# A change to a kernel

A Trainium2 kernel in Tile. Each change is traced through the code before it is run; then its result is given, and at the end why.

## The inputs

From the reference program:

~~~python
D_MODEL = 1024
BATCH = 1
SEQ = 256
DEPTH = 2
CHUNK = 64
N_MIXERS = 2
N_GLA_LAYERS = (DEPTH + 1) // 2
N_LRU_LAYERS = DEPTH // 2
EPS = 1e-6
GLA_HEADS = 4
GLA_DK = D_MODEL // 2 // GLA_HEADS
GLA_DV = D_MODEL // GLA_HEADS
GLA_QK = GLA_HEADS * GLA_DK
GLA_VD = GLA_HEADS * GLA_DV
GLA_GATE_RANK = 16
GLA_GATE_TAU = 16.0
GLA_IN = 2 * GLA_QK + 2 * GLA_VD + GLA_GATE_RANK
LRU_WIDTH = D_MODEL
LRU_BLOCKS = 4
LRU_BLOCK_W = LRU_WIDTH // LRU_BLOCKS
CONV_W = 4
LRU_C = 8.0
N_EXPERTS = 16
N_GROUPS = 4
EXPERTS_PER_GROUP = N_EXPERTS // N_GROUPS
TOP_K = 2
D_EXPERT = 512
kernel_name = "hybrid_gla_rglru_grouped_moe_adaln"
_drawn_inputs = setup_inputs
def setup_inputs(seed: int = 0) -> dict:
    key = jax.random.key(seed)
    ks = iter(jax.random.split(key, 40))
    f32 = jnp.float32
    def nrm(shape, scale):
        return jax.random.normal(next(ks), shape, f32) * scale
    def gain(shape):
        return 1.0 + nrm(shape, 0.05)
    D = D_MODEL
    p = {}
    p["x"] = nrm((BATCH, SEQ, D), 1.0)
    p["c"] = nrm((BATCH, D), 1.0)
    p["gla_w_in"] = nrm((N_GLA_LAYERS, D, GLA_IN), D ** -0.5)
    p["gla_w_gate_up"] = nrm((N_GLA_LAYERS, GLA_GATE_RANK, GLA_QK), GLA_GATE_RANK ** -0.5)
    p["gla_b_gate"] = nrm((N_GLA_LAYERS, GLA_QK), 0.1)
    p["gla_norm_g"] = gain((N_GLA_LAYERS, GLA_DV))
    p["gla_w_out"] = nrm((N_GLA_LAYERS, GLA_VD, D), GLA_VD ** -0.5)
    p["lru_w_in"] = nrm((N_LRU_LAYERS, D, 2 * LRU_WIDTH), D ** -0.5)
    p["lru_conv_w"] = nrm((N_LRU_LAYERS, CONV_W, LRU_WIDTH), CONV_W ** -0.5)
    p["lru_conv_b"] = nrm((N_LRU_LAYERS, LRU_WIDTH), 0.02)
    p["lru_w_r"] = nrm((N_LRU_LAYERS, LRU_BLOCKS, LRU_BLOCK_W, LRU_BLOCK_W), LRU_BLOCK_W ** -0.5)
    p["lru_b_r"] = nrm((N_LRU_LAYERS, LRU_BLOCKS, LRU_BLOCK_W), 0.02)
    p["lru_w_i"] = nrm((N_LRU_LAYERS, LRU_BLOCKS, LRU_BLOCK_W, LRU_BLOCK_W), LRU_BLOCK_W ** -0.5)
    p["lru_b_i"] = nrm((N_LRU_LAYERS, LRU_BLOCKS, LRU_BLOCK_W), 0.02)
    u = jax.random.uniform(next(ks), (N_LRU_LAYERS, LRU_WIDTH), f32, 0.9, 0.999)
    a_base = u ** (1.0 / LRU_C)
    p["lru_lambda"] = jnp.log(a_base) - jnp.log1p(-a_base)
    p["lru_w_out"] = nrm((N_LRU_LAYERS, LRU_WIDTH, D), LRU_WIDTH ** -0.5)
    p["router_w"] = nrm((D, N_EXPERTS), D ** -0.5)
    p["router_bias"] = nrm((N_EXPERTS,), 0.01)
    p["moe_w_gate"] = nrm((DEPTH, N_EXPERTS, D, D_EXPERT), D ** -0.5)
    p["moe_w_up"] = nrm((DEPTH, N_EXPERTS, D, D_EXPERT), D ** -0.5)
    p["moe_w_down"] = nrm((DEPTH, N_EXPERTS, D_EXPERT, D), D_EXPERT ** -0.5)
    p["norm_mix_g"] = gain((DEPTH, D))
    p["norm_ffn_g"] = gain((DEPTH, D))
    p["ada_w"] = nrm((DEPTH, D, 6 * D), 0.5 * D ** -0.5)
    p["ada_b"] = nrm((DEPTH, 6 * D), 0.02)
    p["final_norm_g"] = gain((D,))
    return p
def setup_inputs(seed=0):
    import zlib
    import numpy as np
    out = dict(_drawn_inputs(seed))
    spreads = {}
    factors = {'lru_conv_b': 2.69, 'lru_b_r': 64.0, 'lru_b_i': 8.0}
    for name, (base, spread) in spreads.items():
        noise = np.random.default_rng([zlib.crc32(name.encode()), seed]).standard_normal(out[name].shape)
        drawn = base * np.exp(spread * noise) if base else spread * noise
        out[name] = __import__('jax').numpy.asarray(drawn.astype(out[name].dtype))
    for name, factor in factors.items():
        out[name] = (out[name] * factor).astype(out[name].dtype)
    return out
~~~

## The kernel

This version passes the check below. Parts that the changes do not touch are left out, as marked.

~~~python
from contextlib import ExitStack
import concourse.bass as bass
import concourse.tile as tile
from concourse import mybir
from concourse.bass import ds
F32 = mybir.dt.float32
I32 = mybir.dt.int32
AF = mybir.ActivationFunctionType
OP = mybir.AluOpType
AX = mybir.AxisListType
PSUM = bass.MemoryType.PSUM
P = 128
D = 1024
S = 256
NM = S // P
DE = 512
NE = 16
# ... lines 18 to 21 left out
UNITS = [
# ... lines 23 to 33 left out
SLOTS = 15
class Stream:
    def __init__(self, pool, look):
        self.pool, self.look = pool, look
        self.fns, self.names, self.tiles = [], [], []
        self.at = 0
        self.also = {}
    def add(self, name, *fns):
# ... lines 42 to 50 left out
    def get(self, name):
        assert self.names[self.at] == name, (self.names[self.at], name)
        self.ahead(self.at + self.look)
        t = self.tiles[self.at]
        self.tiles[self.at] = None
        self.at += 1
        return t
def trunk(ctx, tc, I, out):
    nc = tc.nc
    V, A, G, T = nc.vector, nc.scalar, nc.gpsimd, nc.tensor
    cst = ctx.enter_context(tc.tile_pool(name="cst", bufs=1))
    ring = ctx.enter_context(tc.tile_pool(name="ring", bufs=SLOTS))
    wk = ctx.enter_context(tc.tile_pool(name="wk", bufs=1))
    sm = ctx.enter_context(tc.tile_pool(name="sm", bufs=2))
    pp = ctx.enter_context(tc.tile_pool(name="pp", bufs=8, space=PSUM))
    stream = Stream(ring, SLOTS - 4)
    def bank():
        return pp.tile([P, 512], F32, name="ps")
    def big(name):
        return ring.tile([P, 2048], F32, name="w")
    def mid(name):
        return wk.tile([P, 1024], F32, name="mid", tag="mid", bufs=3)
    def s2(name):
        return sm.tile([P, 512], F32, name="s2", tag="s2", bufs=6)
    x = cst.tile([P, NM, D], F32, name="x")
    cond = cst.tile([P, 8], F32, name="cond")
    nc.sync.dma_start(cond, I["c"].rearrange("b (p j) -> p (b j)", j=8))
    tab = cst.tile([P, 512], F32, name="tab")
    V.memset(tab, 0.0)
    B_GATE, ADA_B, NORM, FINAL, GLA_G = 16, 17, 41, 49, 51
# ... lines 81 to 88 left out
    ident = cst.tile([P, P], F32, name="ident")
    ones = cst.tile([P, P], F32, name="ones")
    after = cst.tile([P, P], F32, name="after")
# ... lines 92 to 98 left out
    V.tensor_scalar(ident, iot, pid, None, op0=OP.is_equal)
    V.tensor_scalar(strict, iot, pid, None, op0=OP.is_gt)
# ... lines 101 to 103 left out
    V.tensor_scalar(after, iot, pid, None, op0=OP.is_lt)
# ... lines 105 to 110 left out
    V.tensor_scalar(putab, utab, pid, None, op0=OP.add)
# ... lines 112 to 115 left out
    be, ce = bc[:, 0], bc[:, 1]
# ... lines 117 to 119 left out
        at = 0
# ... lines 121 to 145 left out
    ps = bank()
    T.matmul(ps[:, 0:NE], ones[0:1, :], rows, start=True, stop=True)
    V.tensor_copy(rb, ps[:, 0:NE])
    def ada_piece(l, col, hh):
        def f(t):
            nc.sync.dma_start(t.rearrange("p (j n) -> p j n", j=4),
                              I["ada_w"][l].rearrange("(p j) n -> p j n", j=8)[:, 4 * hh:4 * hh + 4, col:col + 512])
        return f
    def ada_pieces(l, which, hf):
        return [ada_piece(l, which * D + 512 * hf, hh) for hh in range(2)]
# ... lines 156 to 171 left out
    def moe_piece(l, name, kind, i, s):
        src = I[name][l]
        n, j = (512, 4) if name != "moe_w_down" else (256, 2)
        def f(t):
            if kind == "s":
                a = src[i, s * n:(s + 1) * n, :].rearrange("(p j) n -> p (j n)", j=j)
            else:
                if (l, 0) not in regs:
                    for r in range(ND):
                        regs[l, r] = nc.sync.value_load(order[l][0:1, r:r + 1], min_val=NS, max_val=NE - 1)
                a = src[ds(regs[l, i], 1), s * n:(s + 1) * n, :].rearrange("o (p j) n -> (o p) (j n)", j=j)
            nc.sync.dma_start(t, a)
        return f
    def moe_pieces(l, unit):
        return [moe_piece(l, name, kind, i, s) for name in ("moe_w_gate", "moe_w_up", "moe_w_down")
                for s in range(2) for kind, i, n in unit]
    lw_in = I["lru_w_in"][0]
    def plan(l, text):
        for n in text.split():
            if n[0] == "a":
                stream.add("a", *ada_pieces(l, int(n[1]), int(n[2])))
            elif n[0] == "A":
                stream.add("a", *ada_pieces(1, int(n[1]), int(n[2])))
            elif n[0] == "i":
                w = (gw_in, lw_in)[l]
                stream.add("i", k_piece(w, 0, int(n[1]) * 512), k_piece(w, 1, int(n[1]) * 512))
            elif n == "r":
                stream.add("r", gate_piece(I["lru_w_r"][0]), gate_piece(I["lru_w_i"][0]))
            elif n == "o":
                stream.add("o", *[row_piece(I[("gla_w_out", "lru_w_out")[l]][0], q) for q in range(4)])
            else:
                stream.add("u", *moe_pieces(l, UNITS[int(n[1])]))
    def load_x():
# ... lines 205 to 211 stand in the diff
        T.matmul(ps[:, 0:n], ident[:, r:r + 1].to_broadcast([P, P]), tab[:, 0:n], start=True, stop=True)
        d = s2("gain")
        A.copy(d[:, 0:n], ps[:, 0:n])
        return d[:, 0:n]
# ... lines 216 to 237 stand in the diff
                for j in range(4):
                    k = hh * 4 + j
                    if k:
                        V.scalar_tensor_tensor(acc, w[:, j], cond[:, k:k + 1], acc, op0=OP.mult, op1=OP.add)
# ... lines 242 to 258 stand in the diff
        ada(l, 3 * i + 2, g)
        return g
    def stats(m):
        ss = sm.tile([P, 2], F32, name="ss")
        junk = s2("junk")
        for hf in range(2):
            A.activation(junk, x[:, m, hf * 512:(hf + 1) * 512], AF.Square, scale=1.0 / 32.0,
                         accum_out=ss[:, hf:hf + 1])
        r = sm.tile([P, 1], F32, name="rstd")
        V.scalar_tensor_tensor(r, ss[:, 0:1], EPS, ss[:, 1:2], op0=OP.add, op1=OP.add)
        G.tensor_tensor(r, r, half[:, 0:1], op=OP.pow)
        return r
    def new_h():
        return wk.tile([P, NM, D], F32, name="h"), wk.tile([P, 8, S], F32, name="hT")
    def modulate(h, m, r, g, s):
        for hf in range(2):
            sl = slice(hf * 512, (hf + 1) * 512)
            V.scalar_tensor_tensor(h[:, m, sl], x[:, m, sl], r, g[:, sl], op0=OP.mult, op1=OP.mult)
            V.tensor_add(h[:, m, sl], h[:, m, sl], s[:, sl])
    def turn_h(h, hT, m):
        hv = h[:, m, :].rearrange("t (b p j) -> t b j p", b=2, j=4)
        for b in range(2):
            ps = bank()
            for j in range(4):
                T.transpose(ps[:, j * P:(j + 1) * P], hv[:, b, j, :], ident)
            (A.copy if b == 0 else V.tensor_copy)(
                hT[:, 4 * b:4 * b + 4, m * P:(m + 1) * P], ps.rearrange("p (j t) -> p j t", j=4))
    def norm_mod(g, s):
        h, hT = new_h()
        for m in range(NM):
# ... lines 289 to 295 stand in the diff
        R = route_begin()
        def part(m, hf):
            sl = slice(hf * 512, (hf + 1) * 512)
            ps = bank()
            for k in range(8):
                T.matmul(ps, yT[:, k, m * P:(m + 1) * P], w[k // 2][:, k % 2, sl], start=k == 0, stop=k == 7)
            tmp = s2("tmp")
            V.tensor_mul(tmp, ps, gate[:, sl])
            V.tensor_add(x[:, m, sl], x[:, m, sl], tmp)
# ... lines 305 to 320 stand in the diff
        return h, hT, R
    def tok_proj(hT, m, w):
        ps = bank()
        for k in range(8):
            T.matmul(ps, hT[:, k, m * P:(m + 1) * P], w[k // 4][:, k % 4, :], start=k == 0, stop=k == 7)
        return ps
    def get2():
        return [stream.get("i").rearrange("p (j n) -> p j n", j=4) for _ in range(2)]
    def gla(h, hT):
        ps = bank()
        for k in range(8):
            T.matmul(ps[0:16, 0:S], wa[:, k, :], hT[:, k, :], start=k == 0, stop=k == 7)
        alr = sm.tile([17, S], F32, name="alr", bufs=1)
        V.memset(alr, 1.0)
        V.tensor_copy(alr[0:16], ps[0:16, 0:S])
        v = big("v").rearrange("p (m n) -> p m n", m=2)
        la = mid("la").rearrange("p (m n) -> p m n", m=2)
        ed = mid("ed").rearrange("p (m n) -> p m n", m=2)
        w = get2()
        for m in range(NM):
            A.copy(v[:, m, 0:512], tok_proj(hT, m, w))
        fill()
        for m in range(NM):
            ps = bank()
            T.matmul(ps, alr[:, m * P:(m + 1) * P], tab[0:17], start=True, stop=True)
            A.activation(ed[:, m], ps, AF.Abs)
            A.activation(ed[:, m], ed[:, m], AF.Exp, scale=-1.0)
            A.activation(ed[:, m], ed[:, m], AF.Ln, bias=1.0)
            V.scalar_tensor_tensor(la[:, m], ps, 0.0, ed[:, m], op0=OP.min, op1=OP.subtract)
        w = get2()
        for m in range(NM):
            A.copy(v[:, m, 512:1024], tok_proj(hT, m, w))
        fill()
        psg = bank()
        for m in range(NM):
            ps = bank()
            T.matmul(ps, after, la[:, m], start=True, stop=True)
            A.activation(ed[:, m], ps, AF.Exp, scale=1.0 / 16.0)
            for hd in range(4):
                T.matmul(psg[:, hd * 4 + 2 * m:hd * 4 + 2 * m + 2], la[:, m, hd * P:(hd + 1) * P], chunk,
                         start=True, stop=True)
        gam = sm.tile([P, 16], F32, name="gam", bufs=1)
        A.activation(gam, psg[:, 0:16], AF.Exp, scale=1.0 / 16.0)
        kd = h.rearrange("p m (c n) -> p (m c) n", c=2)
        w = get2()
        for m in range(NM):
            ps = tok_proj(hT, m, w)
            for c in range(2):
                V.scalar_tensor_tensor(kd[:, 2 * m + c], ps, chunk[:, c:c + 1], ed[:, m], op0=OP.mult, op1=OP.mult)
        fill(2)
        qT = mid("qT").rearrange("p (h t) -> p h t", h=4)
        w = get2()
        for hd in range(4):
            ps = bank()
# ... lines 375 to 381 stand in the diff
            for h2 in range(2):
                ps = bank()
                for hh in range(2):
                    hd = 2 * h2 + hh
                    T.matmul(ps[:, hh * 256:(hh + 1) * 256], kd[:, c, hd * P:(hd + 1) * P],
                             v[:, c // 2, hd * 256:(hd + 1) * 256], start=True, stop=True)
                for hh in range(2):
                    hd = 2 * h2 + hh
                    if c == 0:
                        V.tensor_copy(St[c][:, hd], ps[:, hh * 256:(hh + 1) * 256])
                    else:
                        V.scalar_tensor_tensor(St[c][:, hd], St[c - 1][:, hd], gam[:, hd * 4 + c:hd * 4 + c + 1],
                                               ps[:, hh * 256:(hh + 1) * 256], op0=OP.mult, op1=OP.add)
# ... lines 395 to 443 stand in the diff
        T.transpose(ps[:, 0:64], cvr, ident[0:64, 0:64])
        V.tensor_copy(cv, ps[:, 0:64])
        lam = cv[:, 56:64]
        e = sm.tile([P, 8], F32, name="lc_e", bufs=1)
        s = sm.tile([P, 8], F32, name="lc_s", bufs=1)
        q = sm.tile([P, 8], F32, name="lc_q", bufs=1)
        t = sm.tile([P, 8], F32, name="lc_t", bufs=1)
        A.activation(e, lam, AF.Abs)
        A.activation(e, e, AF.Exp, scale=-1.0)
        V.tensor_scalar(s, e, 2.0, None, op0=OP.add)
        V.reciprocal(s, s)
        V.tensor_mul(s, s, e)
        V.tensor_mul(q, s, s)
        V.tensor_scalar(t, q, 2.0 / 17.0, 2.0 / 15.0, op0=OP.mult, op1=OP.add)
        for n in (13, 11, 9, 7, 5, 3, 1):
            V.tensor_mul(t, t, q)
            V.tensor_scalar(t, t, 2.0 / n, None, op0=OP.add)
        V.tensor_mul(t, t, s)
        V.tensor_scalar(q, lam, -1.0, 0.0, op0=OP.mult, op1=OP.max)
        V.tensor_add(t, t, q)
        sp = cst.tile([P, 2, 8], F32, name="sp")
        V.tensor_scalar(sp[:, 0], t, -8.0, None, op0=OP.mult)
        V.tensor_scalar(sp[:, 1], t, 4.0, None, op0=OP.mult)
        return cv, sp
    def lru(h, hT, cv, sp):
        xp = big("xp").rearrange("p (c t) -> p c t", c=8)
        xc = big("xc").rearrange("p (c t) -> p c t", c=8)
        def chan(w, ct):
            ps = bank()
            for k in range(8):
                T.matmul(ps[:, 0:S], w[k // 4][:, k % 4, ct * P:(ct + 1) * P], hT[:, k, :], start=k == 0, stop=k == 7)
            return ps[:, 0:S]
        for cc in range(2):
            w = get2()
            for ct in range(4):
                c = 4 * cc + ct
                A.copy(xp[:, c], chan(w, ct))
                V.tensor_scalar(xc[:, c], xp[:, c], cv[:, 24 + c:25 + c], cv[:, 32 + c:33 + c], op0=OP.mult, op1=OP.add)
                for j in range(1, 4):
                    V.scalar_tensor_tensor(xc[:, c, j:], xp[:, c, 0:S - j], cv[:, 24 - 8 * j + c:25 - 8 * j + c],
                                           xc[:, c, j:], op0=OP.mult, op1=OP.add)
        fill()
        wr = stream.get("r").rearrange("p (b n) -> p b n", b=8)
        wi = stream.get("r").rearrange("p (b n) -> p b n", b=8)
        r = big("r").rearrange("p (c t) -> p c t", c=8)
        ig = xp
        th = big("th").rearrange("p (c t) -> p c t", c=8)
        def gates(wg, dst, off):
            for b in range(4):
                for jt in range(2):
                    c = 2 * b + jt
                    ps = bank()
                    for it in range(2):
                        T.matmul(ps[:, 0:S], wg[:, 2 * b + it, jt * P:(jt + 1) * P], xc[:, 2 * b + it, :],
                                 start=it == 0, stop=it == 1)
                    A.activation(dst[:, c], ps[:, 0:S], AF.Sigmoid, bias=cv[:, off + c:off + c + 1])
        def gate_branch():
            w = get2()
            return w
        gates(wr, r, 40)
        for c in range(8):
            A.activation(th[:, c], r[:, c], AF.Tanh, scale=sp[:, 1, c:c + 1])
        gates(wi, ig, 48)
        fill(2)
        for c in range(8):
            A.activation(r[:, c], r[:, c], AF.Exp, scale=sp[:, 0, c:c + 1])
        for c in range(0, 8, 4):
            A.activation(th[:, c:c + 4], th[:, c:c + 4], AF.Sqrt)
        for c in range(0, 8, 4):
            q = slice(c, c + 4)
            G.tensor_tensor(ig[:, q], ig[:, q], xc[:, q], op=OP.mult)
            V.scalar_tensor_tensor(th[:, q], r[:, q], 1.0, th[:, q], op0=OP.add, op1=OP.mult)
            V.tensor_mul(th[:, q], th[:, q], ig[:, q])
        for c in range(8):
            V.tensor_tensor_scan(xc[:, c], r[:, c], th[:, c], 0.0, OP.mult, OP.add)
        gb = big("gb").rearrange("p (c t) -> p c t", c=8)
        for cc in range(2):
            w = get2()
            for ct in range(4):
                c = 4 * cc + ct
                A.activation(gb[:, c], chan(w, ct), AF.Gelu_apprx_tanh)
            fill(2 + cc)
        for c in range(0, 8, 4):
            V.tensor_mul(gb[:, c:c + 4], xc[:, c:c + 4], gb[:, c:c + 4])
        return gb
    def rt(name, *shape):
        return sm.tile([P, *shape], F32, name="r_" + name, bufs=1)
# ... lines 531 to 543 stand in the diff
        V.tensor_add(pr[:, :, 3:5], s4[:, :, 0:2], s4[:, :, 2:4])
        V.tensor_add(pr[:, :, 5:6], s4[:, :, 0:1], s4[:, :, 3:4])
        V.tensor_reduce(gs, pr, axis=AX.X, op=OP.max)
        def first_max(src, n, dst):
            mx = rt("mx", 1)
            V.tensor_reduce(mx, src, axis=AX.X, op=OP.max)
            V.scalar_tensor_tensor(dst, src, mx, desc[:, 16 - n:16], op0=OP.is_equal, op1=OP.mult)
            V.tensor_reduce(mx, dst, axis=AX.X, op=OP.max)
            V.tensor_scalar(dst, dst, mx, None, op0=OP.is_equal)
        first_max(gs, NG, goh)
        V.tensor_scalar(goh, goh, BIG, -BIG, op0=OP.mult, op1=OP.add)
        V.tensor_tensor(s4, s4, goh[:, :, None].to_broadcast([P, NG, 4]), op=OP.add)
        first_max(sel, NE, oh[:, 0])
        V.scalar_tensor_tensor(sel, oh[:, 0], -4.0 * BIG, sel, op0=OP.mult, op1=OP.add)
        first_max(sel, NE, oh[:, 1])
        V.tensor_add(ohs, oh[:, 0], oh[:, 1])
    def route_count(R, m):
        ps = R["ps"]
        if m == 0:
            T.matmul(ps[:, 0:NE], strict, R["ohs"][:, 0], start=True, stop=True)
        else:
            T.matmul(ps[:, NE:2 * NE], ones, R["ohs"][:, 0], start=True, stop=False)
            T.matmul(ps[:, NE:2 * NE], strict, R["ohs"][:, 1], start=False, stop=True)
            T.matmul(ps[:, 2 * NE:3 * NE], ones, R["ohs"][:, 0], start=True, stop=False)
            T.matmul(ps[:, 2 * NE:3 * NE], ones, R["ohs"][:, 1], start=False, stop=True)
    def slots(R, tab, name, ms):
        n = len(ms)
        m0 = ms[0]
        pos = R["ps"][:, m0 * NE:(m0 + n) * NE].rearrange("p (m e) -> p m e", m=n)
        ov, sl = rt("ov" + name, n, NE), rt(f"sl{n}", n, NE)
        pw, sv, su = rt(f"pw{n}", n, 2, NE), rt("sv" + name, n * 2), rt("su" + name, n * 2, 8)
        V.tensor_tensor(ov, pos, tab[:, 1, None, :].to_broadcast([P, n, NE]), op=OP.is_ge)
        V.tensor_tensor(sl, pos, tab[:, 0, None, :].to_broadcast([P, n, NE]), op=OP.add)
        V.scalar_tensor_tensor(sl, ov, FAR, sl, op0=OP.mult, op1=OP.add)
        V.tensor_tensor(pw, R["oh"][:, m0:m0 + n], sl[:, :, None, :].to_broadcast([P, n, 2, NE]), op=OP.mult)
        V.tensor_reduce(sv, pw.rearrange("p m c e -> p (m c) e"), axis=AX.X, op=OP.add)
        V.tensor_tensor(su, sv[:, :, None].to_broadcast([P, 2 * n, 8]), utab[:, None, :].to_broadcast([P, 2 * n, 8]),
                        op=OP.subtract)
        return ov, sv, su
    def one_hot(su, u, name):
        oh = sm.tile([P, P], F32, name=name)
        V.tensor_scalar(oh, iot, su[:, 0, u:u + 1], None, op0=OP.is_equal)
        V.scalar_tensor_tensor(oh, iot, su[:, 1, u:u + 1], oh, op0=OP.is_equal, op1=OP.add)
        return oh
    def gather(h, m, oh, ps):
        hv = h[:, m, :].rearrange("t (b p j) -> t b j p", b=2, j=4)
        for k in range(8):
            b, j = k // 4, k % 4
            T.matmul(ps[b][:, j * P:(j + 1) * P], hv[:, b, j, :], oh, start=m == 0 and j == 0, stop=m == 1 and j == 3,
                     skip_group_check=True)
    def gather_begin(R, h):
        xy = big("xy")
        R["gps"] = [bank(), bank()]
        gather(h, 0, one_hot(slots(R, bc0, "0", [0])[2], 0, "oh0"), R["gps"])
        return xy[:, 0:D].rearrange("p (j t) -> p j t", j=8), xy[:, D:2 * D]
# ... lines 599 to 604 left out
    def route_end(l, R):
        cnt = rt("cnt", NE)
        V.tensor_copy(cnt, R["ps"][:, 2 * NE:3 * NE])
# ... lines 608 to 611 left out
        V.tensor_reduce(rank, cmp, axis=AX.X, op=OP.add)
# ... lines 613 to 616 left out
        V.tensor_reduce(ordf, prod, axis=AX.X, op=OP.add)
# ... lines 618 to 620 left out
        for i, dst in ((0, be), (1, ce)):
            V.tensor_mul(prod, cmp, rtab[:, i, None, :].to_broadcast([P, ND, ND]))
            V.tensor_reduce(dst[:, NS:], prod, axis=AX.X, op=OP.add)
        ov, sv, su = slots(R, bc, "", [0, 1])
        pw, den, wv = rt("pw2", NM, 2, NE), rt("den", NM), R["wv"]
        V.tensor_tensor(pw, R["oh"], R["sc"][:, :, None, :].to_broadcast([P, NM, 2, NE]), op=OP.mult)
# ... lines 627 to 631 left out
        V.tensor_tensor(ovf, cnt, ce, op=OP.is_gt)
        V.tensor_reduce(fl, ovf, axis=AX.X, op=OP.max)
# ... lines 634 to 640 left out
        sr = mid("sr")
        for q in range(2):
            ps = bank()
            T.matmul(ps, ones, dg[:, 4 * q:4 * q + 4].rearrange("p q t -> p (q t)"), start=True, stop=True)
            A.copy(sr[:, q * 512:(q + 1) * 512], ps)
        R.update(ov=ov, su=su, sr=sr.rearrange("p (q t) -> p q t", q=4), flag=fli)
    def moe(l, h, hT, R, g2):
        def prepare(u, su):
            xy = big("xy")
            xg = xy[:, 0:D].rearrange("p (j t) -> p j t", j=8)
            ps = [bank(), bank()]
            for m in range(NM):
                gather(h, m, one_hot(su[:, 2 * m:2 * m + 2], u, f"oh{m}"), ps)
            gather_copy(ps, xg)
            return xg, xy[:, D:2 * D]
        def weigh(u):
            sr = R["sr"]
            wt = s2("wt").rearrange("p (c t) -> p c t", c=2)
            for c in range(2):
                V.scalar_tensor_tensor(wt[:, c], sr[:, c], putab[:, u:u + 1], sr[:, 2 + c], op0=OP.is_equal, op1=OP.mult)
            V.tensor_add(wt[:, 0], wt[:, 0], wt[:, 1])
            return wt[:, 0]
        def groups(unit):
            w = min(n for _, _, n in unit)
            w = {1: 1, 2: 2, 4: 4}[w]
            res, at = [], 0
            for i, (_, _, n) in enumerate(unit):
                for q in range(0, n, w):
                    res.append((i, (at + q) * 32, w * 32))
                at += n
            return res
        def up_proj(unit, xg):
            ps = bank()
            for s in range(2):
                w = [stream.get("u").rearrange("p (j n) -> p j n", j=4) for _ in unit]
                for j in range(4):
                    k = 4 * s + j
                    for i, p0, n in groups(unit):
                        T.matmul(ps[p0:p0 + n], xg[:, k, p0:p0 + n], w[i][:, j, :], start=k == 0, stop=k == 7)
            return ps
        def down_proj(unit, aT):
            ps = [bank(), bank()]
            for s in range(2):
                w = [stream.get("u").rearrange("p (j n) -> p j n", j=2) for _ in unit]
                for j in range(2):
                    k = 2 * s + j
                    for hf in range(2):
                        for i, p0, n in groups(unit):
                            T.matmul(ps[hf][p0:p0 + n], aT[:, k, p0:p0 + n], w[i][:, j, hf * 512:(hf + 1) * 512],
                                     start=k == 0, stop=k == 3)
            return ps
        def scatter(y, wt):
            for m in range(NM):
                for hf in range(2):
                    sl = slice(hf * 512, (hf + 1) * 512)
# ... lines 696 to 705 stand in the diff
            pu = up_proj(unit, xg)
            act = s2("act")
            A.activation(act, pg, AF.Silu)
            V.tensor_mul(act, act, pu)
            if u + 1 < len(UNITS):
                xg, yn = prepare(u + 1, R["su"])
            wt = weigh(u)
            ps = bank()
            av = act.rearrange("t (b p j) -> t b j p", b=2, j=2)
            for k in range(4):
                T.transpose(ps[:, k * P:(k + 1) * P], av[:, k // 2, k % 2, :], ident)
            aT = s2("aT").rearrange("p (k t) -> p k t", k=4)
            A.copy(aT, ps.rearrange("p (k t) -> p k t", k=4))
            py = down_proj(unit, aT)
            for hf in range(2):
                sl = slice(hf * 512, (hf + 1) * 512)
                V.tensor_mul(y[:, sl], py[hf], g2[:, sl])
# ... lines 723 to 793 stand in the diff
    h, hT = norm_mod(gn, sn)
    g1 = gate_vec(1, 0)
# ... lines 796 to 811 stand in the diff
        "router_bias", "moe_w_gate", "moe_w_up", "moe_w_down", "norm_mix_g", "norm_ffn_g", "ada_w", "ada_b",
        "final_norm_g"]
def kernel(**inputs):
    import numpy as np
    import concourse.bacc as bacc
    from concourse.bass_utils import run_bass_kernel_spmd
    nc = bacc.Bacc("TRN2", target_bir_lowering=False, num_devices=1)
    arrays, aps = {}, {}
    for name in _INS:
        a = np.ascontiguousarray(inputs[name])
        arrays[f"in_{name}_dram"] = a
        aps[name] = nc.dram_tensor(f"in_{name}_dram", a.shape, mybir.dt.from_np(a.dtype), kind="ExternalInput").ap()
    out = nc.dram_tensor("out_0_dram", (1, S, D), F32, kind="ExternalOutput").ap()
    with tile.TileContext(nc) as tc, ExitStack() as ctx:
        trunk(ctx, tc, aps, out)
    r = run_bass_kernel_spmd(nc, [arrays], core_ids=[0])
    return r.results[0]["out_0_dram"]
~~~

## The check

Each version is built for the chip and then run in the instruction-level simulator with its race detector on. The run must end, and the outputs must be finite and agree with the reference within bounds. A version can fail by a data race, a semaphore race, a deadlock, NaN or inf, wrong values, a read of memory that it has not written, or a refusal by the build. The simulator fills memory that was never written with NaN and refuses most reads of bytes that still belong to an earlier tile. Tile gives a tile its slot at its first write; tiles of one tag take their slots in the order in which the code first writes them, while other ready work may be reordered; a deadlock over slots is found when the kernel is built. The race detector takes semaphore waits and drains, with what follows from them, as order. Queue order serves between TensorE's matmuls and transposes, except in the row-tile case below; on another engine it does not order a compute instruction's write after an earlier compute instruction's read, whatever the distance. It also counts as data races, when nothing orders them, two engines on one PSUM bank and 32-partition quadrant, reads included; two matmuls from different row tiles of one tiling mode into one bank and quadrant; and two Pool instructions in which different Q7 cores both read or both write the same 16 partitions, the cores being counted from each operand's start partition. A wait on an engine's compute instruction covers its earlier compute instructions. Most reads of SBUF or PSUM bytes last written under another tensor's name are refused, padding included.

## Change 1, to the kernel above

~~~diff
--- before.py
+++ after.py
@@ -205,7 +205,7 @@
         for m in range(NM):
             nc.sync.dma_start(x[:, m, :], I["x"][0, m * P:(m + 1) * P, :])
     stream.also[4] = load_x
-    plan(0, "a10 a11 a00 a01 i2 a20 i3 a21 i1 a40 a41 i0 a30 i4 a31 a50 i5 a51 A10 A11 A00 A01 o u0 u1 u2 u3 u4 u5 u6 u7")
+    plan(0, "a00 a10 a11 a01 i2 a20 i3 a21 i1 a40 a41 i0 a30 a31 a50 i4 a51 A10 i5 A11 A00 A01 o u0 u1 u2 u3 u4 u5 u6 u7")
     plan(1, "i2 i3 a20 r a21 a40 i0 a41 a30 i1 a31 a50 a51 o u0 u1 u2 u3 u4 u5 u6 u7")
     def bcast_row(r, n=512):
         ps = bank()
@@ -216,22 +216,21 @@
     jobs, owed = [], []
     def ada(l, which, dst, gain=None):
         jobs.extend((l, which, hf, dst, gain) for hf in range(2))
-    def settle(hold=0):
-        while len(owed) > hold:
-            acc, d, gain = owed.pop(0)
+    def settle(n=99):
+        for _ in range(min(n, len(owed))):
+            d, gain = owed.pop(0)
             if gain is not None:
                 gain = bcast_row(gain)
             ps = bank()
-            T.matmul(ps, ones, acc, start=True, stop=True)
+            T.matmul(ps, ones, d, start=True, stop=True)
             if gain is None:
                 A.copy(d, ps)
             else:
                 V.scalar_tensor_tensor(d, ps, 1.0, gain, op0=OP.add, op1=OP.mult)
-    def fill(n=1, hold=0, room=None):
+    def fill(n=1):
         for _ in range(min(n, len(jobs))):
             l, which, hf, dst, gain = jobs.pop(0)
-            sl = slice(hf * 512, (hf + 1) * 512)
-            acc = room.pop(0) if room else s2("acc")
+            acc = dst[:, hf * 512:(hf + 1) * 512]
             r = ADA_B + l * 12 + which * 2 + hf
             for hh in range(2):
                 w = stream.get("a").rearrange("p (j n) -> p j n", j=4)
@@ -242,17 +241,30 @@
                     else:
                         V.tensor_scalar(acc, w[:, j], cond[:, k:k + 1], None, op0=OP.mult)
             V.scalar_tensor_tensor(acc, tab, ident[:, r:r + 1], acc, op0=OP.mult, op1=OP.add)
-            settle(hold)
-            owed.append((acc, dst[:, sl], gain + hf if gain is not None else None))
+            owed.append((acc, gain + hf if gain is not None else None))
+    def ada_now(l, which, dst, hf):
+        ps = bank()
+        r = ADA_B + l * 12 + which * 2 + hf
+        T.matmul(ps, ident[:, r:r + 1].to_broadcast([P, P]), tab, start=True, stop=False)
+        for k in range(8):
+            if k % 4 == 0:
+                w = stream.get("a").rearrange("p (j n) -> p j n", j=4)
+            T.matmul(ps, cond[:, k:k + 1].to_broadcast([P, P]), w[:, k % 4], start=False, stop=k == 7)
+        A.copy(dst[:, hf * 512:(hf + 1) * 512], ps)
     def drain():
-        while jobs:
-            fill()
+        fill(len(jobs))
         settle()
-    def scale_shift(l, i):
+    def scale_shift(l, i, now=False):
         g = wk.tile([P, D], F32, name="gsc", bufs=2)
         s = wk.tile([P, D], F32, name="gsh", bufs=2)
+        if now:
+            ada_now(l, 3 * i, s, 0)
         ada(l, 3 * i + 1, g, NORM + 4 * i + 2 * l)
-        ada(l, 3 * i, s)
+        if now:
+            drain()
+            ada_now(l, 3 * i, s, 1)
+        else:
+            ada(l, 3 * i, s)
         return g, s
     def gate_vec(l, i):
         g = wk.tile([P, D], F32, name="gate", bufs=2)
@@ -289,7 +301,7 @@
             modulate(h, m, stats(m), g, s)
             turn_h(h, hT, m)
         return h, hT
-    def out_route(yT, gate, g, s):
+    def out_route(yT, gate, g, s, rest=None):
         w = [stream.get("o").rearrange("p (j n) -> p j n", j=2) for _ in range(4)]
         stream.look = SLOTS - 2
         h, hT = new_h()
@@ -305,16 +317,20 @@
         part(0, 0)
         part(0, 1)
         modulate(h, 0, stats(0), g, s)
+        if rest:
+            rest()
         part(1, 0)
         turn_h(h, hT, 0)
-        route_tile(R, hT, 0)
+        logits(R, hT, 0)
         part(1, 1)
+        settle(2)
+        modulate(h, 1, stats(1), g, s)
+        choose(R, 0)
         route_count(R, 0)
+        turn_h(h, hT, 1)
+        logits(R, hT, 1)
         xg, y = gather_begin(R, h)
-        settle()
-        modulate(h, 1, stats(1), g, s)
-        turn_h(h, hT, 1)
-        route_tile(R, hT, 1)
+        choose(R, 1)
         route_count(R, 1)
         gather_end(R, h, xg)
         R.update(xg=xg, y=y)
@@ -375,7 +391,7 @@
             for k in range(8):
                 T.matmul(ps[:, 0:S], w[k // 4][:, k % 4, hd * P:(hd + 1) * P], hT[:, k, :], start=k == 0, stop=k == 7)
             A.activation(qT[:, hd], ps[:, 0:S], AF.Copy, scale=128.0 ** -0.5)
-        fill()
+        fill(3)
         Sb = [big("S").rearrange("p (c n) -> p c n", c=2) for _ in range(2)]
         St = [Sb[c // 2][:, c % 2].rearrange("p (h n) -> p h n", h=4) for c in range(4)]
         for c in range(4):
@@ -395,49 +411,59 @@
         ngB = sm.tile([P, 256], F32, name="ngB", bufs=1)
         V.tensor_copy(ngB, bcast_row(GLA_G, 256))
         sg = big("sg").rearrange("p (m n) -> p m n", m=2)
-        def g_part(hf):
-            w = get2()
-            for m in range(NM):
-                ps = tok_proj(hT, m, w)
-                d = sg[:, m, hf * 512:(hf + 1) * 512]
-                A.activation(d, ps, AF.Silu)
-                d3 = d.rearrange("p (h n) -> p h n", h=2)
-                V.tensor_mul(d3, d3, ngB[:, None, :].to_broadcast([P, 2, 256]))
-        g_part(0)
-        fill(2)
-        g_part(1)
-        settle()
-        fill(1)
-        late = mid("late")
-        fill(2, 3, [late[:, 0:512], late[:, 512:1024]])
-        for m in range(NM):
+        def g_part(hf, m, w):
+            ps = tok_proj(hT, m, w)
+            d = sg[:, m, hf * 512:(hf + 1) * 512]
+            A.activation(d, ps, AF.Silu)
+            d3 = d.rearrange("p (h n) -> p h n", h=2)
+            V.tensor_mul(d3, d3, ngB[:, None, :].to_broadcast([P, 2, 256]))
+        def o_part(m):
             pso = [bank(), bank()]
             ss = sm.tile([P, 4], F32, name="ss4")
             junk = s2("tmp")
+            o = [pso[hd // 2][:, (hd % 2) * 256:(hd % 2 + 1) * 256] for hd in range(4)]
             for hd in range(4):
-                o = pso[hd // 2][:, (hd % 2) * 256:(hd % 2 + 1) * 256]
                 for c in range(2):
-                    T.matmul(o[64 * c:64 * c + 64], qT[:, hd, m * P + 64 * c:m * P + 64 * c + 64], St[2 * m + c][:, hd],
-                             start=True, stop=True)
+                    T.matmul(o[hd][64 * c:64 * c + 64], qT[:, hd, m * P + 64 * c:m * P + 64 * c + 64],
+                             St[2 * m + c][:, hd], start=True, stop=True)
             for hd in range(4):
-                o = pso[hd // 2][:, (hd % 2) * 256:(hd % 2 + 1) * 256]
-                A.activation(junk[:, 0:256], o, AF.Square, accum_out=ss[:, hd:hd + 1])
+                A.activation(junk[:, 0:256], o[hd], AF.Square, accum_out=ss[:, hd:hd + 1])
             V.tensor_scalar(ss, ss, 1.0 / 256.0, EPS, op0=OP.mult, op1=OP.add)
             G.tensor_tensor(ss, ss, half[:, 0:4], op=OP.pow)
-            for hd in range(4):
-                o = pso[hd // 2][:, (hd % 2) * 256:(hd % 2 + 1) * 256]
+            return o, ss
+        def gated(m, hf, o, ss):
+            for hd in (2 * hf, 2 * hf + 1):
                 d = sg[:, m, hd * 256:(hd + 1) * 256]
-                V.scalar_tensor_tensor(d, o, ss[:, hd:hd + 1], d, op0=OP.mult, op1=OP.mult)
-        oT = big("oT").rearrange("p (k t) -> p k t", k=8)
-        for m in range(NM):
-            for b in range(2):
-                ps = bank()
-                for j in range(4):
-                    k = 4 * b + j
-                    T.transpose(ps[:, j * P:(j + 1) * P], sg[:, m, k * P:(k + 1) * P], ident)
-                (A.copy if b == 0 else V.tensor_copy)(
-                    oT[:, 4 * b:4 * b + 4, m * P:(m + 1) * P], ps.rearrange("p (j t) -> p j t", j=4))
-        return oT
+                V.scalar_tensor_tensor(d, o[hd], ss[:, hd:hd + 1], d, op0=OP.mult, op1=OP.mult)
+        oT = []
+        def turn(m, hf):
+            ps = bank()
+            for j in range(4):
+                k = 4 * hf + j
+                T.transpose(ps[:, j * P:(j + 1) * P], sg[:, m, k * P:(k + 1) * P], ident)
+            (A.copy if hf == 0 else V.tensor_copy)(
+                oT[0][:, 4 * hf:4 * hf + 4, m * P:(m + 1) * P], ps.rearrange("p (j t) -> p j t", j=4))
+        w = get2()
+        for m in range(NM):
+            g_part(0, m, w)
+        fill(2)
+        os = [o_part(m) for m in range(NM)]
+        for m in range(NM):
+            gated(m, 0, *os[m])
+        settle(4)
+        w = get2()
+        g_part(1, 0, w)
+        fill(1)
+        gated(0, 1, *os[0])
+        oT.append(big("oT").rearrange("p (k t) -> p k t", k=8))
+        for m in range(NM):
+            turn(m, 0)
+        g_part(1, 1, w)
+        gated(1, 1, *os[1])
+        turn(0, 1)
+        settle(2)
+        fill(2)
+        return oT[0], lambda: turn(1, 1)
     def lru_consts():
         cv = cst.tile([P, 64], F32, name="cv")
         ps = bank()
@@ -531,13 +557,14 @@
     def route_begin():
         A.activation(rt("pre", 1), half[:, 0:1], AF.Sigmoid)
         return dict(sc=rt("sc", NM, NE), oh=rt("oh", NM, 2, NE), ohs=rt("ohs", NM, NE), wv=rt("wv", NM, 2), ps=bank())
-    def route_tile(R, hT, m):
+    def logits(R, hT, m):
         ps = bank()
         for k in range(8):
             T.matmul(ps[:, 0:NE], hT[:, k, m * P:(m + 1) * P], rw[:, k, :], start=k == 0, stop=k == 7)
-        sc, oh, ohs, wv = R["sc"][:, m], R["oh"][:, m], R["ohs"][:, m], R["wv"][:, m]
+        A.activation(R["sc"][:, m], ps[:, 0:NE], AF.Sigmoid)
+    def choose(R, m):
+        sc, oh, ohs = R["sc"][:, m], R["oh"][:, m], R["ohs"][:, m]
         sel, pr, gs, goh = rt("sel", NE), rt("pr", NG, 6), rt("gs", NG), rt("goh", NG)
-        A.activation(sc, ps[:, 0:NE], AF.Sigmoid)
         V.tensor_add(sel, sc, rb)
         s4 = sel.rearrange("p (g k) -> p g k", k=4)
         V.tensor_add(pr[:, :, 0:3], s4[:, :, 0:3], s4[:, :, 1:4])
@@ -696,10 +723,70 @@
                     ps = bank()
                     T.matmul(ps, wt[:, m * P:(m + 1) * P], y[:, sl], start=True, stop=True)
                     V.tensor_add(x[:, m, sl], x[:, m, sl], ps)
+        def overflow():
+            flag = nc.values_load(R["flag"][0:1, 0:1], min_val=0, max_val=1)
+            with tc.If(flag > 0):
+                co = sm.tile([P, NM, NE], F32, name="o_co", bufs=1)
+                c2 = sm.tile([P, NM, NE], F32, name="o_c2", bufs=1)
+                for m in range(NM):
+                    V.tensor_scalar(co[:, m], R["oh"][:, m, 0], R["wv"][:, m, 0:1], None, op0=OP.mult)
+                    V.scalar_tensor_tensor(c2[:, m], R["oh"][:, m, 1], R["wv"][:, m, 1:2], co[:, m],
+                                           op0=OP.mult, op1=OP.add)
+                V.tensor_mul(co, c2, R["ov"])
+                with tc.For_i(0, NE, 1) as e:
+                    def load(name, n, j, q):
+                        t = wk.tile([P, NM, D], F32, name="h").rearrange("p m n -> p (m n)")
+                        nc.sync.dma_start(t, I[name][l][ds(e, 1), q * n:(q + 1) * n, :]
+                                          .rearrange("o (p j) n -> (o p) (j n)", j=j))
+                        return t.rearrange("p (j n) -> p j n", j=j)
+                    cc = sm.tile([P, NM], F32, name="o_cc", bufs=1)
+                    V.tensor_copy(cc[:, :, None], co[:, :, ds(e, 1)])
+                    pgu = []
+                    for name in ("moe_w_gate", "moe_w_up"):
+                        pm = [bank() for _ in range(NM)]
+                        for q in range(2):
+                            w = load(name, 512, 4, q)
+                            for m in range(NM):
+                                for j in range(4):
+                                    k = 4 * q + j
+                                    T.matmul(pm[m], hT[:, k, m * P:(m + 1) * P], w[:, j], start=k == 0, stop=k == 7)
+                        pgu.append(pm)
+                    aTs = []
+                    am, tm = mid("o_act"), mid("o_aT")
+                    for m in range(NM):
+                        act = am[:, m * DE:(m + 1) * DE]
+                        A.activation(act, pgu[0][m], AF.Silu)
+                        V.tensor_mul(act, act, pgu[1][m])
+                        ps = bank()
+                        av = act.rearrange("t (b p j) -> t b j p", b=2, j=2)
+                        for k in range(4):
+                            T.transpose(ps[:, k * P:(k + 1) * P], av[:, k // 2, k % 2, :], ident)
+                        aT = tm[:, m * DE:(m + 1) * DE].rearrange("p (k t) -> p k t", k=4)
+                        A.copy(aT, ps.rearrange("p (k t) -> p k t", k=4))
+                        aTs.append(aT)
+                    py = [[bank() for _ in range(2)] for _ in range(NM)]
+                    for q in range(2):
+                        w = load("moe_w_down", 256, 2, q)
+                        for m in range(NM):
+                            for hf in range(2):
+                                for j in range(2):
+                                    k = 2 * q + j
+                                    T.matmul(py[m][hf], aTs[m][:, k], w[:, j, hf * 512:(hf + 1) * 512],
+                                             start=k == 0, stop=k == 3)
+                    for m in range(NM):
+                        for hf in range(2):
+                            sl = slice(hf * 512, (hf + 1) * 512)
+                            tmp = am[:, hf * 512:(hf + 1) * 512]
+                            V.scalar_tensor_tensor(tmp, py[m][hf], cc[:, m:m + 1], g2[:, sl], op0=OP.mult, op1=OP.mult)
+                            V.tensor_add(x[:, m, sl], x[:, m, sl], tmp)
         xg, y = R["xg"], R["y"]
         route_end(l, R)
         pend = None
         for u, unit in enumerate(UNITS):
+            if u == len(UNITS) - 1:
+                overflow()
+            if u == 1:
+                settle()
             pg = up_proj(unit, xg)
             if pend:
                 scatter(*pend)
@@ -723,71 +810,14 @@
             pend = (y, wt)
             y = yn
         scatter(*pend)
-        flag = nc.values_load(R["flag"][0:1, 0:1], min_val=0, max_val=1)
-        with tc.If(flag > 0):
-            co = sm.tile([P, NM, NE], F32, name="o_co", bufs=1)
-            c2 = sm.tile([P, NM, NE], F32, name="o_c2", bufs=1)
-            for m in range(NM):
-                V.tensor_scalar(co[:, m], R["oh"][:, m, 0], R["wv"][:, m, 0:1], None, op0=OP.mult)
-                V.scalar_tensor_tensor(c2[:, m], R["oh"][:, m, 1], R["wv"][:, m, 1:2], co[:, m],
-                                       op0=OP.mult, op1=OP.add)
-            V.tensor_mul(co, c2, R["ov"])
-            with tc.For_i(0, NE, 1) as e:
-                def load(name, n, j, q):
-                    t = wk.tile([P, NM, D], F32, name="h").rearrange("p m n -> p (m n)")
-                    nc.sync.dma_start(t, I[name][l][ds(e, 1), q * n:(q + 1) * n, :]
-                                      .rearrange("o (p j) n -> (o p) (j n)", j=j))
-                    return t.rearrange("p (j n) -> p j n", j=j)
-                cc = sm.tile([P, NM], F32, name="o_cc", bufs=1)
-                V.tensor_copy(cc[:, :, None], co[:, :, ds(e, 1)])
-                pgu = []
-                for name in ("moe_w_gate", "moe_w_up"):
-                    pm = [bank() for _ in range(NM)]
-                    for q in range(2):
-                        w = load(name, 512, 4, q)
-                        for m in range(NM):
-                            for j in range(4):
-                                k = 4 * q + j
-                                T.matmul(pm[m], hT[:, k, m * P:(m + 1) * P], w[:, j], start=k == 0, stop=k == 7)
-                    pgu.append(pm)
-                aTs = []
-                for m in range(NM):
-                    act = s2("act")
-                    A.activation(act, pgu[0][m], AF.Silu)
-                    V.tensor_mul(act, act, pgu[1][m])
-                    ps = bank()
-                    av = act.rearrange("t (b p j) -> t b j p", b=2, j=2)
-                    for k in range(4):
-                        T.transpose(ps[:, k * P:(k + 1) * P], av[:, k // 2, k % 2, :], ident)
-                    aT = s2("aT").rearrange("p (k t) -> p k t", k=4)
-                    A.copy(aT, ps.rearrange("p (k t) -> p k t", k=4))
-                    aTs.append(aT)
-                py = [[bank() for _ in range(2)] for _ in range(NM)]
-                for q in range(2):
-                    w = load("moe_w_down", 256, 2, q)
-                    for m in range(NM):
-                        for hf in range(2):
-                            for j in range(2):
-                                k = 2 * q + j
-                                T.matmul(py[m][hf], aTs[m][:, k], w[:, j, hf * 512:(hf + 1) * 512],
-                                         start=k == 0, stop=k == 3)
-                for m in range(NM):
-                    for hf in range(2):
-                        sl = slice(hf * 512, (hf + 1) * 512)
-                        tmp = s2("tmp")
-                        V.scalar_tensor_tensor(tmp, py[m][hf], cc[:, m:m + 1], g2[:, sl], op0=OP.mult, op1=OP.mult)
-                        V.tensor_add(x[:, m, sl], x[:, m, sl], tmp)
-    g, s = scale_shift(0, 0)
-    drain()
+    g, s = scale_shift(0, 0, now=True)
     h, hT = norm_mod(g, s)
     g1 = gate_vec(0, 0)
     g, s = scale_shift(0, 1)
     g2 = gate_vec(0, 1)
     gn, sn = scale_shift(1, 0)
-    oT = gla(h, hT)
-    late = mid("late")
-    fill(2, 5, [late[:, 0:512], late[:, 512:1024]])
-    h, hT, R = out_route(oT, g1, g, s)
+    oT, rest = gla(h, hT)
+    h, hT, R = out_route(oT, g1, g, s, rest)
     moe(0, h, hT, R, g2)
     stream.look = SLOTS - 4
     cv, sp = lru_consts()
@@ -796,16 +826,19 @@
     g, s = scale_shift(1, 1)
     g2 = gate_vec(1, 1)
     yT = lru(h, hT, cv, sp)
-    drain()
+    fill(len(jobs))
+    settle()
     h, hT, R = out_route(yT, g1, g, s)
+    fg = wk.tile([P, D], F32, name="gsc", bufs=2)
+    for hf in range(2):
+        V.tensor_copy(fg[:, hf * 512:(hf + 1) * 512], bcast_row(FINAL + hf))
     moe(1, h, hT, R, g2)
-    fg = [bcast_row(FINAL + hf) for hf in range(2)]
     o = mid("o"), mid("o")
     for m in range(NM):
         r = stats(m)
         for hf in range(2):
             sl = slice(hf * 512, (hf + 1) * 512)
-            V.scalar_tensor_tensor(o[m][:, sl], x[:, m, sl], r, fg[hf], op0=OP.mult, op1=OP.mult)
+            V.scalar_tensor_tensor(o[m][:, sl], x[:, m, sl], r, fg[:, sl], op0=OP.mult, op1=OP.mult)
         (nc.sync if m == 0 else A).dma_start(out[0, m * P:(m + 1) * P, :], o[m])
 _INS = ["x", "c", "gla_w_in", "gla_w_gate_up", "gla_b_gate", "gla_norm_g", "gla_w_out", "lru_w_in", "lru_conv_w",
         "lru_conv_b", "lru_w_r", "lru_b_r", "lru_w_i", "lru_b_i", "lru_lambda", "lru_w_out", "router_w",
~~~

### Trace

1. Hunks in order.
   - `plan(0)`: reorders the "a" and "i" entries.
   - `settle`/`fill`: the accumulator moves from an `s2` tile into the destination half. `settle(n)` pops n entries, and `fill` no longer settles.
   - `ada_now`: a PSUM-accumulated form. `scale_shift(now=True)` uses it.
   - `out_route`: takes `rest`, splits `route_tile` into `logits` and `choose`, and calls `settle(2)`.
   - `gla`: `fill(3)`; `g_part`, `o_part`, `gated` and `turn` are interleaved, and the last turn is returned as a lambda.
   - `moe`: the overflow block becomes a function called before the last unit, with `mid` in place of `s2`; `settle()` runs at u == 1.
   - Trunk: `late` goes away, and `fg` becomes a `gsc` tile.

2. Does the stream order match the gets? `get` asserts the name only, so a swapped "a" would give wrong values.
   - `scale_shift(0,0,now=True)`: `ada_now` half 0 takes a00, `drain()` runs the two jobs a10 and a11, and `ada_now` half 1 takes a01. The plan starts "a00 a10 a11 a01".
   - Jobs are then queued as a20 a21 a40 a41 a30 a31 a50 a51 A10 A11 A00 A01.
   - gla gives i2, a20, i3, a21, i1, `fill(2)` a40 a41, i0, `fill(3)` a30 a31 a50, i4, `fill(2)` a51 A10, i5, `fill(1)` A11, `fill(2)` A00 A01, then o. The plan string reads the same.
   - Layer 1: i2 i3, a20, r r, a21 a40, i0, a41 a30, i1, `fill(3)` a31 a50 a51, o. It matches the unchanged plan.

3. Is every vector settled before its reader? An unsettled half would hold per-partition partial sums.
   - `owed` before `settle(4)` is a20 a21 a40 a41 a30 a31 a50 a51 A10; that call finishes a20 to a41.
   - `settle(2)` after A11 finishes a30 a31. Thus g1, g and s are complete before `part(0, 0)` and `modulate(h, 0, ...)`.
   - `settle(2)` in `out_route` takes a50 a51, so g2 is complete before `V.tensor_mul(y[:, sl], py[hf], g2[:, sl])`.
   - `settle()` at u == 1 takes the four A entries, before `norm_mod(gn, sn)`.
   - Layer 1 settles all after `lru`; `settle(2)` then has `min(2, 0)`.

4. Is the in-place settle sound? `T.matmul(ps, ones, d, ...)` reads d and `A.copy(d, ps)` writes it. The copy depends on the matmul through ps, so d has been read. With a gain, the VectorE form has one PSUM input, `ps`, and `gain` in SBUF, as `bcast_row` copies it out. The page on PSUM allows one PSUM tensor input.

5. `ada_now` arithmetic. The first matmul, with `ident[:, r:r + 1]` broadcast as lhsT, gives `tab[r, n]` on every row. Eight more add sum over p of cond[p,k]·w[p,k%4,n]. `w` is fetched at k = 0 and k = 4. `start` is only on the first and `stop` is at k = 7, in one 512-column bank of its own. The Trainium skill's PSUM page says that the first matmul of a group clears the bits and later ones add. This equals the old sum.

6. `gsc`, `gsh` and `gate` have two slots each. First writes of `gsc`: layer-0 g (a10), g (a40), gn (A10). The third needs g(0,0) gone, and its last read is in `norm_mod`, before gla. `gsh` goes a00, a30, A00 likewise. The fourth `gsc` follows `out_route` of layer 0. `fg` is the fifth and reuses gn's slot, last read by layer 1's `norm_mod`. All writers precede `moe(1)`, and the reads of `fg` are after it.

7. `ring`, 15 slots, in gla. The body of `ahead` is left out; look 11 is taken as tiles at to at+10. The i5 pair n, n+1 stays held through `fill(1)`. At get(n+3) the live ones are n, n+1, n+3 to n+13 and sg: 14. S is finished, because both `o_part` calls come earlier. When oT is written n+3 is gone, so 14 again.

8. `ring` in `out_route`: suspicion of a slot deadlock. The four o tiles p to p+3 are held, the fourth get reaches p+13, oT is live, and sg is now live too until `rest()`: 14 + 2 = 16 against 15. So p+13 waits for sg. The release of sg needs `turn(1, 1)`, which reads sg and `ident` and writes oT and a bank. `part(0, *)` needs p to p+3, which are earlier on the SP queue. Nothing before `rest()` reads p+13, and the next ring tile, `xy`, is written after `rest()`. The wait delays one prefetch and closes no cycle. Under an inclusive `ahead`, p+14 would wait for an o tile, which `part(1, 1)` frees, still before `xy`.

9. Order of data in gla. `gated(m, 0)` follows `g_part(0, m, w)`; `turn(m, 0)` follows that; `gated(0, 1)` follows `g_part(1, 0, w)`; `turn(0, 1)` follows it; `gated(1, 1)` precedes the lambda. `part(0, *)` reads oT columns 0 to 127, all written; `part(1, 0)` comes after `rest()`. The four `pso` banks leave at least four for `settle`, `tok_proj` and `turn`. `ss4` has two buffers for two calls.

10. `out_route` routing. `choose(R, 0)` follows `logits(R, hT, 0)`; `route_count(R, 0)` precedes `gather_begin`, which reads those columns. `choose(R, 1)` comes after `logits(R, hT, 1)`. The single-buffer `r_` tiles of the first call are finished in code order before the second. The visible body of `choose` never uses `wv`, so dropping it leaves no missing name. Banks: R's one, gps two, and short-lived others.

11. Overflow before the last unit. `load` takes the one `h` slot: is the old h still read? `prepare(u + 1)` for the last unit ran one trip earlier, so all gathers from h precede. Within `moe`, hT is read only here and has its own slot. `mid` has three: `sr`, still needed by the final `weigh`, plus `o_act` and `o_aT`, exactly three. `tmp` overwrites `am` after the transposes have read it, which Tile orders. The previous unit's py has been read, so the eight banks are free: four for pgu, one transpose, then four for py as pgu frees.

12. The stream across the If: pieces traced before it need releases only by earlier readers, and the body calls no `get`. Tiles held there are the prefetch plus two `xy`: 12 + 2 = 14. Some last-unit pieces may use `regs` after the loop; those registers were loaded earlier on SP, in code that precedes the If. `UNITS` is left out, so their number cannot be formed. Additions to x commute with the later scatters, and `co`, `ov`, `wv` and `flag` are set by `route_end`.

13. Weighing. No race, unwritten read or wrong order was found. The riskiest new hold is sg across the o prefetch, closed by `rest()` standing before `part(1, 0)` and before `xy`. Next is the reuse of h in the moved overflow, closed by `prepare(u + 1, R["su"])` running a unit ahead. The remaining doubt is slot scheduling around the moved If. The forecast is a pass.

Verdict before the run: it passes the check (chance of passing: 82 in 100).

### Result

The version passed the check.

## Why change 1 passed

A near version deadlocked:

~~~text
DeadlockException: Deadlock detected!
Tile s2_2316 (needed by I-2250, BassTileConditionalBlock from kernel.py::728) is waiting for a slot of tag 's2' (without tag= or offset=, a tile's tag is its name) of pool 'sm' (bufs=6); only 1 of that tag's slots is held (by s2_2197), but this control-flow block can't start until as many are free as its body uses.
If the tiles on a line above must be live at the same time, raise bufs= for their tag or give some of them another tag.
  line 857, in kernel: with tile.TileContext(nc) as tc, ExitStack() as ctx:
~~~

From that version to this one:

~~~diff
--- before.py
+++ after.py
@@ -753,6 +753,7 @@
                         pgu.append(pm)
                     aTs = []
+                    am, tm = mid("o_act"), mid("o_aT")
                     for m in range(NM):
-                        act = s2("act")
+                        act = am[:, m * DE:(m + 1) * DE]
                         A.activation(act, pgu[0][m], AF.Silu)
                         V.tensor_mul(act, act, pgu[1][m])
@@ -761,5 +762,5 @@
                         for k in range(4):
                             T.transpose(ps[:, k * P:(k + 1) * P], av[:, k // 2, k % 2, :], ident)
-                        aT = s2("aT").rearrange("p (k t) -> p k t", k=4)
+                        aT = tm[:, m * DE:(m + 1) * DE].rearrange("p (k t) -> p k t", k=4)
                         A.copy(aT, ps.rearrange("p (k t) -> p k t", k=4))
                         aTs.append(aT)
@@ -776,5 +777,5 @@
                         for hf in range(2):
                             sl = slice(hf * 512, (hf + 1) * 512)
-                            tmp = s2("tmp")
+                            tmp = am[:, hf * 512:(hf + 1) * 512]
                             V.scalar_tensor_tensor(tmp, py[m][hf], cc[:, m:m + 1], g2[:, sl], op0=OP.mult, op1=OP.mult)
                             V.tensor_add(x[:, m, sl], x[:, m, sl], tmp)
~~~

The weak place is `overflow()`, moved ahead of the `scatter(*pend)` in the last unit's trip. At that point `pend` still holds a `wt`, an `s2` tile, whose last read is `T.matmul(ps, wt[:, m * P:(m + 1) * P], ...)` in that later scatter.

The deciding rule comes from the message: a control-flow block "can't start until as many are free as its body uses". In the near version the body asked `s2` for two `act`, two `aT` and four `tmp` tiles, 8 requests on 6 slots. One held slot, `s2_2197`, blocked it. The message does not name that tile's variable; by the code it is the pending `wt`, the only `s2` tile written before the block and read after it. Its release needs the matmuls of a scatter that stands after the block. They write `bank()` tiles, a tag the block's body also uses, and tiles of one tag are first written in code order, so they cannot go ahead of the block.

The line that prevents this is `am, tm = mid("o_act"), mid("o_aT")`, with `act`, `aT` and `tmp` cut from those two tiles. The body then needs no `s2` slot. `mid` has `bufs=3`; `sr` must survive for `weigh`, and the other two are free. Reusing `am` for `tmp` is safe: the transposes of `act` come earlier and Tile orders the overwrite.

In the kernel before the change the `s2` tiles were harmless because the `If` stood after the final `scatter(*pend)`, when no `wt` was pending.

On a chip. No chip run of this version is shown, and a pass in the simulator leaves that open.

The trace in hindsight. The forecast was right. Step 11 decided it: it counted `sr`, `o_act` and `o_aT` as exactly three `mid` slots and found the banks and `h` free. It did not name the pending `wt` in `s2`, nor the rule that the slots for all the block's new tiles must be free at its start, so the reason for `mid` was missed; step 13 kept only a general doubt about the moved `If` and ranked the `sg` hold first. The recounts of jobs, `owed` and plan hold. Step 12 is false on one point: `co` is not set by `route_end` but inside `overflow()`, by `V.tensor_mul(co, c2, R["ov"])`. The forecast does not hang on it, since the body writes `co` before it reads it. Steps 7, 8 and 12 rested on the left-out body of `ahead`, and step 12 on the left-out `UNITS`. The result settles the open doubts about slots at build time, for the moved `If` and for the ring.

To carry over. When a Tile `If` block is moved earlier, list for each pool tag the slots its whole body uses and the tiles whose last reader comes after the block. Counting a tile that is in both lists once, the two must fit in `bufs` together unless those later readers can go ahead of the block, since the block starts only when the slots that its body takes for new tiles are free.
